# A change to a kernel

A Trainium2 kernel in Tile. Each change is traced through the code before it is run; then its result is given, and at the end why.

## The inputs

From the reference program:

~~~python
D_MODEL = 1024
BATCH = 1
SEQ = 512
DEPTH = 2
DEC_BATCH = 1
DEC_SEQ = 512
PAST_LEN = 128
PLE_DIM = 256
GRID_W = 64
N_BRANCH = 4
BRANCH_W = D_MODEL // 2
RET_HEADS = 4
RET_QK = BRANCH_W // (2 * RET_HEADS)
RET_V = BRANCH_W // RET_HEADS
RET_CHUNK = 128
ROPE_BASE = 10000.0
NAT_HEADS = 8
NAT_HD = BRANCH_W // NAT_HEADS
NAT_WIN_ROWS = 8
NAT_WIN_COLS = 16
LRU_BLOCKS = 8
LRU_BW = BRANCH_W // LRU_BLOCKS
LRU_CONV = 4
LRU_C = 8.0
HGRN_HEADS = 4
HGRN_DK = BRANCH_W // HGRN_HEADS
HGRN_DV = BRANCH_W // HGRN_HEADS
HGRN_CHUNK = 32
EPS = 1e-6
IN_SPLIT_SIZES = (
    RET_HEADS * RET_QK, RET_HEADS * RET_QK, RET_HEADS * RET_V, BRANCH_W,
    BRANCH_W, BRANCH_W, BRANCH_W, BRANCH_W,
    BRANCH_W, BRANCH_W,
    HGRN_HEADS * HGRN_DK, HGRN_HEADS * HGRN_DK, HGRN_HEADS * HGRN_DK,
    HGRN_HEADS * HGRN_DV, BRANCH_W,
)
W_IN = sum(IN_SPLIT_SIZES)
IN_SPLIT_POINTS = tuple(int(c) for c in np.cumsum(IN_SPLIT_SIZES)[:-1])
F32 = jnp.float32
~~~

The reference program's inputs, by name, type and shape:

~~~text
x_prompt: float32 [1, 512, 1024]
x_sample: float32 [1, 512, 1024]
p_prompt: float32 [2, 1, 512, 256]
p_sample: float32 [2, 1, 512, 256]
norm_mix: float32 [2, 1024]
w_in: float32 [2, 1024, 7168]
ret_decay_logit: float32 [2, 2, 4]
nat_rpb: float32 [2, 8, 15, 31]
lru_conv_w: float32 [2, 4, 512]
lru_conv_b: float32 [2, 512]
lru_wa: float32 [2, 2, 8, 64, 64]
lru_ba: float32 [2, 2, 512]
lru_wx: float32 [2, 2, 8, 64, 64]
lru_bx: float32 [2, 2, 512]
lru_lambda: float32 [2, 2, 512]
hgrn_lb_logits: float32 [2, 2, 512]
hgrn_norm: float32 [2, 512]
w_branch: float32 [2, 4, 512, 1024]
w_merge: float32 [2, 4, 1024, 1024]
w_out: float32 [2, 1024, 1024]
ple_norm: float32 [2, 1024]
w_ple_gate: float32 [2, 1024, 1024]
w_ple_proj: float32 [2, 256, 1024]
final_norm: float32 [1024]
~~~

## The kernel

This version passes the check below. Parts that the changes do not touch are left out, as marked.

~~~python
import itertools
from contextlib import ExitStack
import numpy as np
import concourse.bass as bass
import concourse.tile as tile
from concourse import bacc, mybir
from concourse.bass_utils import run_bass_kernel_spmd
F32 = mybir.dt.float32
F32R = mybir.dt.float32r
U8 = mybir.dt.uint8
AF = mybir.ActivationFunctionType
ALU = mybir.AluOpType
AX = mybir.AxisListType
PSUM = bass.MemoryType.PSUM
DRAM = bass.MemoryType.DRAM
P = 128
T = 512
DM = 1024
KD = 8
DEPTH = 2
EPS = 1e-6
END = object()
SPLIT = np.cumsum([0, 256, 256, 512, 512, 512, 512, 512, 512, 512, 512, 512, 512, 512, 512, 512])
(C_RQ, C_RK, C_RV, C_RG, C_NQ, C_NK, C_NV, C_NG, C_LX, C_LG, C_HQ, C_HFF, C_HFB, C_HI, C_HG) = [
    int(c) for c in SPLIT[:-1]]
# ... lines 26 to 59 left out
UNITS = unit_list()
UIDX = {u: i for i, u in enumerate(UNITS)}
NU = len(UNITS)
VOFF = {}
_n = 0
for _l in range(DEPTH):
    for _name, _w in (("mix", 8), ("ple", 8), ("gain", 4), ("cw", 16), ("cb", 4), ("ba", 8), ("bx", 8)):
        VOFF[(_name, _l)] = _n
        _n += _w
VOFF["fin"] = _n
_n += 8
VOFF["sp"] = _n
_n += 32
VOFF["lb"] = _n
_n += 16
NVEC = _n
class Trunk:
    def __init__(self, ctx, tc, io, order, dbg=None):
        self.tc = tc
        self.nc = tc.nc
        self.io = io
        self.order = order
        self.dbg = dbg or {}
        self.sb = ctx.enter_context(tc.tile_pool(name="sb", bufs=1))
        self.ps = ctx.enter_context(tc.tile_pool(name="ps", bufs=1, space=PSUM))
        self.dr = ctx.enter_context(tc.tile_pool(name="dr", bufs=1, space=DRAM))
    def s2(self, name):
        return self.sb.tile([P, T], F32, tag="s2", name=name, bufs=9)
    def k4(self, name, dt=F32):
        return self.sb.tile([P, 2, T], dt, tag="k4", name=name, bufs=16)
    def flat(self, name, w):
        return self.k4(name)[:].rearrange("p a t -> p (a t)")[:, 0:w]
    def b8(self, name, dt=F32):
        return self.sb.tile([P, 4, T], dt, tag="b8", name=name, bufs=5)
    def m2(self, name):
        return self.sb.tile([P, T], F32, tag="m2", name=name, bufs=8)
    def tiny(self, name, w=4):
        return self.sb.tile([P, w], F32, tag=f"tiny{w}", name=name, bufs=6)
    def mm(self, name):
        return self.ps.tile([P, T], F32, tag="mm", name=name, bufs=4)
    def co(self, name):
        return self.ps.tile([P, T], F32, tag="co", name=name, bufs=4)
    @staticmethod
    def view(t, off, dims):
        ap = t[:] if not isinstance(t, bass.AP) else t
        return bass.AP(ap.tensor, ap.offset + off, [list(ap.ap[0])] + [list(d) for d in dims])
    def setup(self):
        nc, sb, io = self.nc, self.sb, self.io
        def const(name, shape, src):
            t = sb.tile(shape, F32, tag=name, name=name)
            nc.sync.dma_start(out=t, in_=src)
            return t
        self.vec = const("vec", [P, NVEC], io["vec"])
        self.ident = const("ident", [P, P], io["ident"])
        self.cmask = const("cmask", [P, 3, 32], io["cmask"])
        lv = self.flat("lvf", 5 * P).rearrange("p (a t) -> p a t", t=P)
        nc.sync.dma_start(out=lv, in_=io["lvl"])
        self.lvl = sb.tile([P, 5, P], U8, tag="lvl", name="lvl")
        nc.gpsimd.tensor_copy(self.lvl, lv)
        self.ones = sb.tile([P, 1], F32, tag="ones", name="ones")
        nc.vector.memset(self.ones, 1.0)
        self.mhalf = sb.tile([P, 4], F32, tag="mhalf", name="mhalf")
        nc.vector.memset(self.mhalf, -0.5)
        V = nc.vector
        vec = self.vec
        def keep(name, w):
            return sb.tile([P, w], F32, tag=name, name=name)
        x = vec[:, VOFF["sp"]:VOFF["sp"] + 32]
        sp = self.sp = keep("spv", 32)
        ax, u, s, q = keep("sp_a", 32), keep("sp_u", 32), keep("sp_s", 32), keep("sp_q", 32)
        V.tensor_scalar(out=ax, in0=x, scalar1=-1.0, scalar2=None, op0=ALU.mult)
        V.tensor_tensor(out=ax, in0=ax, in1=x, op=ALU.max)
        nc.scalar.activation(u, ax, AF.Exp, scale=-1.0)
        V.tensor_scalar_add(s, u, 2.0)
        V.reciprocal(s, s)
        V.tensor_mul(s, s, u)
        V.tensor_mul(u, s, s)
        V.tensor_scalar(out=q, in0=u, scalar1=2.0 / 17.0, scalar2=None, op0=ALU.mult)
        for n in range(7, 0, -1):
            V.scalar_tensor_tensor(out=q, in0=q, scalar=2.0 / (2 * n + 1), in1=u, op0=ALU.add, op1=ALU.mult)
        V.scalar_tensor_tensor(out=q, in0=q, scalar=2.0, in1=s, op0=ALU.add, op1=ALU.mult)
        V.tensor_scalar(out=sp, in0=x, scalar1=-1.0, scalar2=0.0, op0=ALU.mult, op1=ALU.max)
        V.tensor_add(sp, sp, q)
        self.cA = keep("cA", 16)
        V.tensor_scalar(out=self.cA, in0=sp[:, 0:16], scalar1=-4.0, scalar2=None, op0=ALU.mult)
        self.lgam = keep("lgam", 16)
        V.tensor_scalar(out=self.lgam, in0=sp[:, 16:32], scalar1=-1.0, scalar2=None, op0=ALU.mult)
        lo = VOFF["lb"]
        a0, a1 = vec[:, lo:lo + 8], vec[:, lo + 8:lo + 16]
        mx, e0, e1, rs, lb = keep("lb_m", 8), keep("lb_e0", 8), keep("lb_e1", 8), keep("lb_r", 8), keep("lb_v", 16)
        V.tensor_tensor(out=mx, in0=a0, in1=a1, op=ALU.max)
        V.tensor_sub(e0, a0, mx)
        V.tensor_sub(e1, a1, mx)
        nc.scalar.activation(e0, e0, AF.Exp)
        nc.scalar.activation(e1, e1, AF.Exp)
        V.tensor_add(rs, e0, e1)
        V.reciprocal(rs, rs)
# ... lines 157 to 162 left out
        V.tensor_scalar(out=self.fa, in0=lb, scalar1=-0.5, scalar2=0.5, op0=ALU.mult, op1=ALU.add)
        V.tensor_scalar(out=self.fb, in0=lb, scalar1=0.5, scalar2=0.5, op0=ALU.mult, op1=ALU.add)
        V.tensor_scalar(out=self.ka, in0=self.fa, scalar1=0.5, scalar2=None, op0=ALU.mult)
        V.tensor_scalar(out=self.nka, in0=self.fa, scalar1=-0.5, scalar2=None, op0=ALU.mult)
# ... lines 167 to 171 left out
        self.hh = sb.tile([P, KD, T], F32R, tag="hh", name="hh")
        self.hl = sb.tile([P, KD, T], F32R, tag="hl", name="hl")
        self.R = [sb.tile([P, 4], F32, tag=f"R{g}", name=f"R{g}") for g in range(2)]
        self.bd = sb.tile([P, 16, 64], F32, tag="bd", name="bd")
    def vcol(self, name, l, i):
        o = (VOFF[name] if l is None else VOFF[(name, l)]) + i
        return self.vec[:, o:o + 1]
    def split(self, src, hi, lo, scale=1.0):
        nc = self.nc
        nc.scalar.activation(hi, src, AF.Copy, scale=scale)
        if scale == 1.0:
            nc.vector.tensor_sub(lo, src, hi.bitcast(F32))
        else:
            nc.vector.scalar_tensor_tensor(out=lo, in0=src, scalar=scale, in1=hi.bitcast(F32), op0=ALU.mult,
                                           op1=ALU.subtract)
    def weights(self, l, unit):
        nc, sb = self.nc, self.sb
        i = UIDX[unit]
        raw = sb.tile([P, DM], F32, tag="wr", name=f"wr{i}", bufs=3)
        nc.sync.dma_start(out=raw, in_=self.io["wu"][l, i])
        hi = sb.tile([P, DM], F32R, tag="wh", name=f"wh{i}", bufs=2)
        lo = sb.tile([P, DM], F32R, tag="wl", name=f"wl{i}", bufs=2)
        self.split(raw, hi[:], lo[:])
        return hi, lo
    def mm3(self, out, wh, wl, xh, xl, start, stop):
        t = self.nc.tensor
        t.matmul(out, lhsT=wh, rhs=xh, start=start, stop=False)
        t.matmul(out, lhsT=wh, rhs=xl, start=False, stop=False)
        t.matmul(out, lhsT=wl, rhs=xh, start=False, stop=stop)
    def ztile(self, l, unit, xh=None, xl=None, bank=None):
        wh, wl = self.weights(l, unit)
        ps = (bank or self.mm)("z")
# ... lines 204 to 210 left out
    def vproj(self, l, base, out):
        ps = [self.mm(f"v{c}") for c in range(4)]
        for q in range(4):
            wh, wl = self.weights(l, ("v", base, q))
            for kk in range(2):
                k = 2 * q + kk
                w = slice(512 * kk, 512 * kk + 512)
                for c in range(4):
                    t = slice(128 * c, 128 * c + 128)
                    self.mm3(ps[c], self.hh[:, k, t], self.hl[:, k, t], wh[:, w], wl[:, w], k == 0, k == KD - 1)
                if k < KD - 1:
                    yield
        V = self.b8("V")
        for c in range(4):
            self.nc.scalar.activation(V[:, c], ps[c], AF.Copy)
        out["V"] = V
        yield
    def rcol(self, sq, n, r):
        nc = self.nc
        c1 = self.co("ss")
        for c in range(4):
            nc.tensor.matmul(c1[:, c:c + 1], lhsT=sq[:, 128 * c:128 * c + 128], rhs=self.ones, start=True, stop=True)
        ms = self.tiny("ms")
        nc.vector.tensor_scalar(out=ms, in0=c1[:, 0:4], scalar1=1.0 / n, scalar2=EPS, op0=ALU.mult, op1=ALU.add)
        nc.gpsimd.tensor_tensor(out=r, in0=ms, in1=self.mhalf, op=ALU.pow)
    def rrow(self, r):
        c2 = self.co("rr")
        for c in range(4):
            self.nc.tensor.matmul(c2[:, 128 * c:128 * c + 128], lhsT=r[:, c:c + 1].to_broadcast([P, P]),
                                  rhs=self.ident, start=True, stop=True)
        return c2
    def rinv(self, sq, n):
        r = self.tiny("rt")
        self.rcol(sq, n, r)
        return self.rrow(r)
    def sumsq(self, acc, x, first, eng=None):
        nc = self.nc
        if first:
            nc.scalar.activation(acc, x, AF.Square)
        else:
            s = self.s2("sq")
            nc.scalar.activation(s, x, AF.Square)
            (eng or nc.gpsimd).tensor_tensor(out=acc, in0=acc, in1=s, op=ALU.add)
    def whole(self, gen):
        try:
            while True:
                next(gen)
        except StopIteration as e:
            return e.value
    def silu2(self, l, unit, name):
        nc = self.nc
        ps = self.whole(self.ztile(l, unit, bank=self.co))
        th = self.s2("th")
        nc.scalar.activation(th, ps, AF.Tanh, scale=0.5)
        g = self.s2(name)
        nc.vector.scalar_tensor_tensor(out=g, in0=th, scalar=1.0, in1=ps, op0=ALU.add, op1=ALU.mult)
        return g
    def finish_head(self, o, gate, gain, name, out):
        nc = self.nc
        sq = self.s2("osq")
        nc.scalar.activation(sq, o, AF.Square)
        t = self.s2("ot")
        if gain is None:
            nc.vector.tensor_mul(t, o, gate)
        else:
            nc.vector.scalar_tensor_tensor(out=t, in0=o, scalar=gain, in1=gate, op0=ALU.mult, op1=ALU.mult)
        yield
        r = self.tiny("rt")
        self.rcol(sq, 128, r)
        yield
        nc.vector.tensor_mul(t, t, self.rrow(r))
        out.append(self.out_pair(t, name))
        yield
    def out_pair(self, t, name):
        b = self.k4("bo" + name, F32R)
        self.split(t, b[:, 0], b[:, 1], 0.5)
        return b
    def x_src(self, g, l, m):
        return self.io["xT"][g, m] if l == 0 else self.x1[g][m]
    def norm_input(self, g, eng=None):
        acc = self.s2("acc")
        for m in range(8):
            x = self.s2("xin")
            self.nc.sync.dma_start(out=x, in_=self.io["xT"][g, m])
            self.sumsq(acc, x, m == 0, eng)
            yield
        self.rcol(acc, DM, self.R[g])
        yield
    def make_h(self, g, l):
        nc = self.nc
        r = self.rrow(self.R[g])
        for k in range(KD):
            x = self.s2("xh")
            nc.sync.dma_start(out=x, in_=self.x_src(g, l, k))
            nc.vector.scalar_tensor_tensor(out=x, in0=x, scalar=self.vcol("mix", l, k), in1=r, op0=ALU.mult,
                                           op1=ALU.mult)
            self.split(x, self.hh[:, k], self.hl[:, k])
            yield
    def d_proj(self, l, n, out):
        nc = self.nc
        q = self.silu2(l, ("z", C_HQ + 128 * n), "q2")
        yield
        f = self.k4("f")
        K = self.k4("K")
        for i, base in ((1, C_HFF), (0, C_HFB)):
            z = yield from self.ztile(l, ("z", base + 128 * n))
            th = self.s2("th")
            nc.scalar.activation(th, z, AF.Tanh, scale=0.5)
            c = 8 * l + 4 * (1 - i) + n
# ... lines 320 to 323 left out
            if i == 0:
                Q = self.k4("Q")
# ... lines 326 to 331 left out
    def hat(self, t, m, b0, size):
        return self.view(t, b0, [[2 * m, size // (2 * m)], [T + m, 2], [1, m]])
    def d_hat(self, K, m):
        kc = self.s2("kc")
        self.nc.scalar.activation(self.view(kc, 0, [[2 * m, T // (2 * m)], [m, 2], [1, m]]), self.hat(K, m, 0, T),
                                  AF.Copy)
        return kc
    def d_low(self, bank, col, kf, qf):
        for b in range(16):
            r0 = 32 * (b % 4)
            self.nc.tensor.matmul(bank[r0:r0 + 32, col + 32 * (b // 4):col + 32 * (b // 4) + 32], lhsT=kf(32 * b),
                                  rhs=qf(32 * b), start=True, stop=True, tile_position=(0, r0))
    def d_core(self, l, n, st, V, out):
        Q, f, K, q, ks, kc = st[n]
        nc = self.nc
        view = self.view
        AT = self.b8("AT")
        ac = self.sb.tile([P, P], F32, tag="ac", name="ac", bufs=2)
        bank = self.co("by")
        self.d_low(bank, 0, lambda o: ks[:, o:o + 32], lambda o: q[:, o:o + 32])
        m = 1
        while m <= 256:
            if m == 8:
                bank = self.co("bx")
            if m <= 16:
                self.d_low(bank, {1: 128, 2: 256, 4: 384, 8: 0, 16: 128}[m], lambda o: kc[:, o:o + 32],
                           lambda o: self.hat(Q, m, o, 32))
            elif m == 32:
                for b in range(8):
                    r0 = 64 * (b % 2)
                    c0 = 256 + 64 * (b // 2)
                    nc.tensor.matmul(bank[r0:r0 + 64, c0:c0 + 64], lhsT=kc[:, 64 * b:64 * b + 64],
                                     rhs=self.hat(Q, m, 64 * b, 64), start=True, stop=True, tile_position=(0, r0))
            elif m == 64:
                c64 = self.co("c64")
                for c in range(4):
                    nc.tensor.matmul(c64[:, 128 * c:128 * c + 128], lhsT=kc[:, 128 * c:128 * c + 128],
                                     rhs=self.hat(Q, m, 128 * c, 128), start=True, stop=True)
            elif m == 128:
                c128 = self.co("c128")
                for c in range(4):
                    d = c % 2
                    o = c ^ 1
                    nc.tensor.matmul(c128[:, 128 * c:128 * c + 128], lhsT=K[:, d, 128 * c:128 * c + 128],
                                     rhs=Q[:, 1 - d, 128 * o:128 * o + 128], start=True, stop=True)
            else:
                c256 = [self.co("c256") for _ in range(2)]
                for half in range(2):
                    for i in range(2):
                        c = 2 * half + i
                        nc.tensor.matmul(c256[half][:, 256 * i:256 * i + 256],
                                         lhsT=K[:, half, 128 * c:128 * c + 128],
                                         rhs=Q[:, 1 - half, 256 * (1 - half):256 * (1 - half) + 256], start=True,
                                         stop=True)
            if m < 256:
                n2 = T // (2 * m)
                full = [[T + m, 2], [2 * m, n2], [1, m]]
                qv, kv = view(Q, 0, full), view(K, 0, full)
                tq = view(f, 1, [[T - 1, 2], [2, n2], [0, m]])
                tk = view(f, T + 1, [[-(T + 1), 2], [2, n2], [0, m]])
                nc.gpsimd.tensor_tensor(out=kv, in0=kv, in1=tk, op=ALU.mult)
                nc.vector.tensor_tensor(out=qv, in0=qv, in1=tq, op=ALU.mult)
                if m < 64:
                    kc = self.d_hat(K, 2 * m)
                if m < 128:
                    nc.vector.tensor_tensor(out=f[:, :, 0:n2], in0=view(f, 0, [[T, 2], [2, n2]]),
                                            in1=view(f, 1, [[T, 2], [2, n2]]), op=ALU.mult)
            if m == 4:
                nc.scalar.activation(ac, bank[:, 0:128], AF.Copy)
                for i in range(3):
                    nc.vector.copy_predicated(ac, self.lvl[:, i], bank[:, 128 * i + 128:128 * i + 256])
            elif m == 32:
                for i in range(2):
                    nc.vector.copy_predicated(ac, self.lvl[:, 3 + i], bank[:, 128 * i:128 * i + 128])
                for r in range(2):
                    p = slice(64 * r, 64 * r + 64)
                    nc.scalar.activation(view(AT[p], 64 * r, [[T + 128, 4], [1, 64]]),
                                         bank[p, 256:512].rearrange("p (c t) -> p c t", t=64), AF.Copy)
                for r in range(4):
                    p = slice(32 * r, 32 * r + 32)
                    nc.scalar.activation(view(AT[p], 32 * r, [[T + 128, 4], [1, 32]]),
                                         ac[p].rearrange("p (c t) -> p c t", t=32), AF.Copy)
            elif m == 64:
                for r in range(2):
                    p = slice(64 * r, 64 * r + 64)
                    nc.scalar.activation(view(AT[p], 64 - 64 * r, [[T + 128, 4], [1, 64]]),
                                         view(c64[p], 64 - 64 * r, [[128, 4], [1, 64]]), AF.Copy)
            elif m == 128:
                nc.scalar.activation(view(AT, 128, [[2 * T + 256, 2], [T - 128, 2], [1, 128]]),
                                     c128[:].rearrange("p (a b t) -> p a b t", b=2, t=128), AF.Copy)
            elif m == 256:
                for half in range(2):
                    nc.scalar.activation(AT[:, 2 * half:2 * half + 2, 256 * (1 - half):256 * (1 - half) + 256],
                                         c256[half][:].rearrange("p (a t) -> p a t", t=256), AF.Copy)
            m *= 2
            yield
        gate = self.silu2(l, ("z", C_HG + 128 * n), "G")
        yield
        o = self.co("do")
        for c in range(4):
            nc.tensor.matmul(o, lhsT=V[:, c, 128 * n:128 * n + 128], rhs=AT[:, c], start=c == 0, stop=c == 3)
        yield from self.finish_head(o, gate, self.vcol("gain", l, n), f"d{n}", out)
    def a_proj(self, l, out):
        nc = self.nc
        yield from self.vproj(l, C_RV, out)
        cs = self.k4("cs")
        nc.sync.dma_start(out=cs[:, 0], in_=self.io["cos"])
        nc.sync.dma_start(out=cs[:, 1], in_=self.io["sin"])
        for nm, base, scale in (("q", C_RQ, 1.0), ("k", C_RK, 0.125)):
            raw = self.k4("raw")
            for i in range(2):
                z = yield from self.ztile(l, ("z", base + 128 * i))
                nc.scalar.activation(raw[:, i], z, AF.Copy, scale=scale)
                if i == 0:
                    yield
            sw = self.k4("sw")
            for b in range(4):
                nc.sync.dma_start(out=sw[32 * b:32 * b + 32], in_=raw[32 * (b ^ 1):32 * (b ^ 1) + 32])
            for i in range(2):
                nc.vector.tensor_mul(raw[:, i], raw[:, i], cs[:, 0])
                nc.gpsimd.tensor_mul(sw[:, i], sw[:, i], cs[:, 1])
                nc.vector.tensor_add(raw[:, i], raw[:, i], sw[:, i])
            out[nm] = raw
            yield
    def a_core(self, l, st, out):
        V, q, k = st["V"], st["q"], st["k"]
        for n in range(4):
            yield from self.a_head(l, n, V, q, k, out)
    def a_head(self, l, n, V, q, k, out):
        nc = self.nc
        dist = self.flat("dist", 896)
        nc.sync.dma_start(out=dist, in_=self.io["dist"])
        band = self.flat("band", 896)
        c0, c1 = 8 * l + n, 8 * l + 4 + n
        nc.vector.tensor_scalar(out=band, in0=dist, scalar1=self.lgam[:, c0:c0 + 1], scalar2=None, op0=ALU.mult)
        nc.vector.scalar_tensor_tensor(out=band, in0=dist, scalar=self.sp[:, 16 + c1:17 + c1], in1=band,
                                       op0=ALU.mult, op1=ALU.min)
        nc.scalar.activation(band, band, AF.Exp)
        nc.gpsimd.tensor_add(band[:, 384:512], band[:, 384:512], self.ident)
        yield
        S = self.b8("S")
        p0 = 64 * (n % 2)
        kt, qt = k[p0:p0 + 64, n // 2], q[p0:p0 + 64, n // 2]
        for c in range(4):
            ps = self.co("as")
            nc.tensor.matmul(ps, lhsT=kt[:, 128 * c:128 * c + 128], rhs=qt, start=True, stop=True)
            nc.vector.tensor_mul(S[:, c], ps, band[:, 384 - 128 * c:896 - 128 * c])
            if c == 1:
                yield
        gate = self.silu2(l, ("z", C_RG + 128 * n), "G")
        yield
        o = self.co("ao")
        for c in range(4):
            nc.tensor.matmul(o, lhsT=V[:, c, 128 * n:128 * n + 128], rhs=S[:, c], start=c == 0, stop=c == 3)
        yield from self.finish_head(o, gate, None, f"a{n}", out)
    def b_proj(self, l, out):
        nc = self.nc
        yield from self.vproj(l, C_NV, out)
        V = out["V"]
        vs = self.dr.tile([8, 64, T], F32, tag="vs", name="vs", bufs=2)
        nc.sync.dma_start(out=vs[:].rearrange("(c a) b f -> (a b) c f", a=2), in_=V)
        vsrc = []
        for b, ks in enumerate((0, 8, 24, 32)):
            if b % 2 == 0:
                t = self.b8("vb")
            for hf in range(2):
                nc.sync.dma_start(out=t[:, 2 * (b % 2) + hf], in_=vs[4 * hf:4 * hf + 4, ks:ks + 32, :])
            vsrc.append([t[:, 2 * (b % 2)], t[:, 2 * (b % 2) + 1]])
        out["v"] = vsrc
        for nm, base, scale in (("q", C_NQ, 0.125), ("k", C_NK, 1.0)):
            out[nm] = []
            for i in range(4):
                if i % 2 == 0:
                    out[nm].append(self.k4("nqk"))
                z = yield from self.ztile(l, ("z", base + 128 * i))
                d = out[nm][i // 2][:, i % 2]
                if nm == "q":
                    nc.scalar.activation(d.rearrange("p (b r i) -> p r b i", b=4, i=16),
                                         z[:].rearrange("p (r b i) -> p r b i", b=4, i=16), AF.Copy, scale=scale)
                else:
                    nc.scalar.activation(d, z, AF.Copy, scale=scale)
                yield
    def b_soft(self, l, h, q, k):
# ... lines 515 to 523 left out
        p0 = 64 * (h % 2)
        qh = q[h // 4][p0:p0 + 64, (h // 2) % 2]
        kh = k[h // 4][p0:p0 + 64, (h // 2) % 2].rearrange("p (r c) -> p r c", c=64)
        S = self.k4("S")
# ... lines 528 to 545 left out
    def b_turn(self, S, pr):
        pt = self.co("bt")
        for i in range(4):
            self.nc.tensor.transpose(pt[:, 128 * i:128 * i + 128],
                                     S[:, 2 * pr + i // 2, 128 * (i % 2):128 * (i % 2) + 128], self.ident)
        t = self.s2("pt")
        self.nc.scalar.activation(t, pt, AF.Copy)
        return t
    def b_val(self, o, pair, pr, pts, vsrc):
        for i in range(2):
            b = 2 * pr + i
            for hf in range(2):
                for e in range(2):
                    h = 2 * pair + e
                    self.nc.tensor.matmul(o[64 * e:64 * e + 64, 128 * b:128 * b + 128],
                                          lhsT=vsrc[b][hf][:, 64 * h:64 * h + 64],
                                          rhs=pts[e][:, 256 * i + 128 * hf:256 * i + 128 * hf + 128], start=hf == 0,
                                          stop=hf == 1, tile_position=(0, 64 * e))
    def b_pair(self, l, pair, Ss, vsrc, out):
        nc = self.nc
        p0 = [self.b_turn(Ss[e], 0) for e in range(2)]
# ... lines 567 to 571 left out
        gate = self.silu2(l, ("z", C_NG + 128 * pair), "G")
# ... lines 573 to 578 left out
        yield
    def b_core(self, l, st, out):
        q, k, v = st["q"], st["k"], st["v"]
        done = object()
        prev = iter(())
        for pair in range(4):
# ... lines 585 to 593 left out
    def c_proj(self, l, out):
# ... lines 595 to 597 left out
        X = self.b8("X")
# ... lines 599 to 633 left out
        nc.scalar.activation(u, u, AF.Sqrt, scale=-0.25)
        nc.gpsimd.tensor_mul(ix, ix, u)
        gate = self.silu2(l, ("z", C_LG + 128 * t), "G")
# ... lines 637 to 675 left out
    def w_out(self, g, l, out):
        nc = self.nc
        xh, xl = [t[:, 0] for t in self.mhl], [t[:, 1] for t in self.mhl]
        acc = out["acc"] = self.s2("acc")
        out["x"], out["h"] = [], []
        for m in range(8):
# ... lines 682 to 696 left out
            yield
    def p_load(self, g, l, st):
        nc = self.nc
        st["p"] = []
# ... lines 701 to 706 left out
    def ple(self, g, l, st):
# ... lines 708 to 726 left out
        for m in range(8):
# ... lines 728 to 737 left out
            if l < DEPTH - 1:
                self.x1[g][m] = self.dr.tile([P, T], F32, tag=f"x{g}_{m}", name=f"x{g}_{m}")
                nc.sync.dma_start(out=self.x1[g][m], in_=xs[m])
            yield
        st["acc2"] = acc
    def close(self, g, l, st):
        nc = self.nc
        if l < DEPTH - 1:
# ... lines 746 to 754 left out
    def show(self, name, bo):
        if name in self.dbg:
            for n in range(4):
                for i in range(2):
                    self.nc.sync.dma_start(out=self.dbg[name][n, i], in_=bo[n][:, i].bitcast(F32))
    @staticmethod
    def mix(dense, *sides):
        credit = [0.0] * len(sides)
        for _ in dense:
            for i, (gen, rate) in enumerate(sides):
                credit[i] += rate
                while credit[i] >= 1.0:
                    credit[i] -= 1.0
                    next(gen, None)
    @staticmethod
    def drain(*gens):
        for g in gens:
            for _ in g:
                pass
    def layer(self, g, l, nxt, prev):
        chain = itertools.chain
        sa, sb_, sc, sd = {}, {}, {}, {}
        a, b, c, d, dst = [], [], [], [], []
        self.mg, self.mhl = [None] * 8, [None] * 8
        self.mix(self.b_proj(l, sb_), (prev, 0.5))
        self.drain(prev)
        bcore = self.b_core(l, sb_, b)
        self.mix(self.a_proj(l, sa), (bcore, 1.0))
        self.mix(chain(self.vproj(l, C_HI, sd), self.c_proj(l, sc)), (bcore, 1.4))
        self.drain(bcore)
        self.show("B", b)
        acore = self.a_core(l, sa, a)
        self.mix(self.d_proj(l, 0, dst), (acore, 1.0))
        ccore = chain(*[self.c_tile(l, t, sc["X"], c) for t in range(4)])
        dcore = [self.d_core(l, n, dst, sd["V"], d) for n in range(4)]
        self.mix(self.merge(l, 1, b, True, False), (acore, 1.0), (dcore[0], 0.35))
        self.drain(acore)
        self.show("A", a)
        self.mix(self.d_proj(l, 1, dst), (dcore[0], 1.0), (ccore, 0.5))
        self.mix(self.merge(l, 0, a, False, False), (chain(dcore[0], dcore[1]), 0.7), (ccore, 0.5))
        self.mix(self.d_proj(l, 2, dst), (chain(dcore[0], dcore[1]), 1.0), (ccore, 0.5))
        self.drain(dcore[0], ccore)
        self.show("C", c)
        self.mix(self.d_proj(l, 3, dst), (dcore[1], 1.0), (dcore[2], 0.5))
        self.mix(self.merge(l, 2, c, False, False), (chain(dcore[1], dcore[2]), 1.0), (dcore[3], 0.7))
        self.drain(*dcore)
        self.show("D", d)
        self.drain(self.merge(l, 3, d, False, True))
        st = {}
        self.p_load(g, l, st)
        side = iter(()) if nxt is None else self.make_h(*nxt)
        self.mix(self.w_out(g, l, st), (side, 0.5))
        self.drain(side)
        self.drain(self.ple(g, l, st))
        return self.close(g, l, st)
    def run(self):
        self.x1 = {0: [None] * 8, 1: [None] * 8}
        self.setup()
        gs = sorted({g for g, l in self.order})
        self.drain(self.norm_input(gs[0], self.nc.vector))
        self.drain(self.make_h(*self.order[0]))
        prev = itertools.chain(*[self.norm_input(g) for g in gs[1:]])
        for i, (g, l) in enumerate(self.order):
            prev = self.layer(g, l, self.order[i + 1] if i + 1 < len(self.order) else None, prev)
        self.drain(prev)
def _pack_unit(w, l, u):
    if u[0] == "z":
        return w["w_in"][l][:, u[1]:u[1] + 128].reshape(8, 128, 128).transpose(1, 0, 2)
    if u[0] == "v":
        return w["w_in"][l][256 * u[2]:256 * u[2] + 256, u[1]:u[1] + 512].reshape(2, 128, 512).transpose(1, 0, 2)
    if u[0] == "br":
        return w["w_branch"][l, u[1]][:, 256 * u[2]:256 * u[2] + 256].reshape(4, 128, 2, 128).transpose(1, 2, 0, 3)
    if u[0] == "pp":
        return w["w_ple_proj"][l][:, 512 * u[1]:512 * u[1] + 512].reshape(2, 128, 4, 128).transpose(1, 2, 0, 3)
    src = {"mg": lambda: w["w_merge"][l, u[1]], "wo": lambda: w["w_out"][l], "pg": lambda: w["w_ple_gate"][l]}[u[0]]()
    return src[:, 128 * u[-1]:128 * u[-1] + 128].reshape(8, 128, 128).transpose(1, 0, 2)
def _arrays(w):
# ... lines 832 to 841 left out
    vec = np.zeros((P, NVEC), f)
    def put(off, arr):
        arr = np.asarray(arr).reshape(-1, P).T
        vec[:, off:off + arr.shape[1]] = arr
    for l in range(DEPTH):
        put(VOFF[("mix", l)], w["norm_mix"][l])
        put(VOFF[("ple", l)], w["ple_norm"][l])
        put(VOFF[("gain", l)], w["hgrn_norm"][l])
        put(VOFF[("cw", l)], w["lru_conv_w"][l].reshape(4, 4, P).transpose(1, 0, 2))
        put(VOFF[("cb", l)], w["lru_conv_b"][l])
        put(VOFF[("ba", l)], w["lru_ba"][l])
        put(VOFF[("bx", l)], w["lru_bx"][l])
        put(VOFF["sp"] + 8 * l, w["lru_lambda"][l])
        put(VOFF["lb"] + 8 * l, w["hgrn_lb_logits"][l])
        vec[:, VOFF["sp"] + 16 + 8 * l:VOFF["sp"] + 24 + 8 * l] = w["ret_decay_logit"][l].reshape(1, 8)
    put(VOFF["fin"], w["final_norm"])
    a["vec"] = vec
    a["rpb"] = np.pad(w["nat_rpb"], ((0, 0), (0, 0), (0, 0), (16, 16)))[:, :, ::-1, ::-1]
    lru = np.stack([w["lru_wa"], w["lru_wx"]], axis=2)
    a["lru"] = lru.reshape(DEPTH, 4, 4, 2, 64, 64).transpose(0, 3, 4, 1, 2, 5).reshape(DEPTH, 2, 64, 16, 64)
    a["ident"] = np.eye(P, dtype=f)
    inv = np.power(f(10000.0), -(np.arange(32, dtype=f) / f(32))).astype(f)
    ang = np.arange(T, dtype=f)[None, :] * inv[:, None]
    cos, sin = np.cos(ang.astype(np.float64)).astype(f), np.sin(ang.astype(np.float64)).astype(f)
    a["cos"] = np.tile(cos, (4, 1))
    a["sin"] = np.concatenate([-sin, sin, -sin, sin])
    a["dist"] = (np.arange(896)[None, :] - 384 - np.arange(P)[:, None]).astype(f)
    s, t = np.arange(P)[:, None] % 32, np.arange(P)[None, :] % 32
    a["lvl"] = np.stack([((s // m) ^ 1) == (t // m) for m in (1, 2, 4, 8, 16)], axis=1).astype(f)
    i, j = np.arange(P)[:, None] % 16, np.arange(32)[None, :]
    cm = []
    for b, ks in ((0, 0), (1, 8), (3, 32)):
        ws = np.clip(16 * b + i - 8, 0, 48)
        cm.append(np.where((ks + j >= ws) & (ks + j < ws + 16), 0.0, -1e30))
    a["cmask"] = np.stack(cm, axis=1).astype(f)
    return {k: np.ascontiguousarray(v) for k, v in a.items()}
def build(nc, arrays, order=((0, 0), (1, 0), (0, 1), (1, 1)), dbg=()):
    io = {k: nc.dram_tensor(k, v.shape, mybir.dt.from_np(v.dtype), kind="ExternalInput").ap()
          for k, v in arrays.items()}
    io["yT"] = nc.dram_tensor("yT", (2, 8, P, T), F32, kind="ExternalOutput").ap()
    d = {k: nc.dram_tensor("dbg" + k, (4, 2, P, T), F32, kind="ExternalOutput").ap() for k in dbg}
# ... lines 883 to 886 left out
def kernel(**inputs):
    w = {k: np.asarray(v) for k, v in inputs.items()}
    arrays = _arrays(w)
    nc = bacc.Bacc("TRN2", target_bir_lowering=False, num_devices=1)
    build(nc, arrays)
    r = run_bass_kernel_spmd(nc, [arrays], core_ids=[0])
    y = r.results[0]["yT"].reshape(2, DM, T)
    return (np.ascontiguousarray(y[0].T)[None], np.ascontiguousarray(y[1].T)[None])
~~~

## The check

Each version is built for the chip and then run in the instruction-level simulator with its race detector on. The run must end, and the outputs must be finite and agree with the reference within bounds. A version can fail by a data race, a semaphore race, a deadlock, NaN or inf, wrong values, a read of memory that it has not written, or a refusal by the build. The simulator fills memory that was never written with NaN and refuses most reads of bytes that still belong to an earlier tile. Tile gives a tile its slot at its first write; tiles of one tag take their slots in the order in which the code first writes them, while other ready work may be reordered; a deadlock over slots is found when the kernel is built. The race detector takes semaphore waits and drains, with what follows from them, as order. Queue order serves between TensorE's matmuls and transposes, except in the row-tile case below; on another engine it does not order a compute instruction's write after an earlier compute instruction's read, whatever the distance. It also counts as data races, when nothing orders them, two engines on one PSUM bank and 32-partition quadrant, reads included; two matmuls from different row tiles of one tiling mode into one bank and quadrant; and two Pool instructions in which different Q7 cores both read or both write the same 16 partitions, the cores being counted from each operand's start partition. A wait on an engine's compute instruction covers its earlier compute instructions. Most reads of SBUF or PSUM bytes last written under another tensor's name are refused, padding included.

## Change 1, to the kernel above

~~~diff
--- before.py
+++ after.py
@@ -69,7 +69,7 @@
 VOFF["fin"] = _n
 _n += 8
 VOFF["sp"] = _n
-_n += 32
+_n += 40
 VOFF["lb"] = _n
 _n += 16
 NVEC = _n
@@ -84,9 +84,9 @@
         self.ps = ctx.enter_context(tc.tile_pool(name="ps", bufs=1, space=PSUM))
         self.dr = ctx.enter_context(tc.tile_pool(name="dr", bufs=1, space=DRAM))
     def s2(self, name):
-        return self.sb.tile([P, T], F32, tag="s2", name=name, bufs=9)
+        return self.sb.tile([P, T], F32, tag="s2", name=name, bufs=11)
     def k4(self, name, dt=F32):
-        return self.sb.tile([P, 2, T], dt, tag="k4", name=name, bufs=16)
+        return self.sb.tile([P, 2, T], dt, tag="k4", name=name, bufs=14)
     def flat(self, name, w):
         return self.k4(name)[:].rearrange("p a t -> p (a t)")[:, 0:w]
     def b8(self, name, dt=F32):
@@ -112,6 +112,7 @@
         self.vec = const("vec", [P, NVEC], io["vec"])
         self.ident = const("ident", [P, P], io["ident"])
         self.cmask = const("cmask", [P, 3, 32], io["cmask"])
+        self.ktab = const("ktab", [P, 16], io["ktab"])
         lv = self.flat("lvf", 5 * P).rearrange("p (a t) -> p a t", t=P)
         nc.sync.dma_start(out=lv, in_=io["lvl"])
         self.lvl = sb.tile([P, 5, P], U8, tag="lvl", name="lvl")
@@ -124,9 +125,9 @@
         vec = self.vec
         def keep(name, w):
             return sb.tile([P, w], F32, tag=name, name=name)
-        x = vec[:, VOFF["sp"]:VOFF["sp"] + 32]
-        sp = self.sp = keep("spv", 32)
-        ax, u, s, q = keep("sp_a", 32), keep("sp_u", 32), keep("sp_s", 32), keep("sp_q", 32)
+        x = vec[:, VOFF["sp"]:VOFF["sp"] + 40]
+        sp = self.sp = keep("spv", 40)
+        ax, u, s, q = keep("sp_a", 40), keep("sp_u", 40), keep("sp_s", 40), keep("sp_q", 40)
         V.tensor_scalar(out=ax, in0=x, scalar1=-1.0, scalar2=None, op0=ALU.mult)
         V.tensor_tensor(out=ax, in0=ax, in1=x, op=ALU.max)
         nc.scalar.activation(u, ax, AF.Exp, scale=-1.0)
@@ -142,8 +143,13 @@
         V.tensor_add(sp, sp, q)
         self.cA = keep("cA", 16)
         V.tensor_scalar(out=self.cA, in0=sp[:, 0:16], scalar1=-4.0, scalar2=None, op0=ALU.mult)
-        self.lgam = keep("lgam", 16)
-        V.tensor_scalar(out=self.lgam, in0=sp[:, 16:32], scalar1=-1.0, scalar2=None, op0=ALU.mult)
+        self.lgam = keep("lgam", 24)
+        V.tensor_scalar(out=self.lgam, in0=sp[:, 16:40], scalar1=-1.0, scalar2=None, op0=ALU.mult)
+        self.kdec = keep("kdec", 16)
+        V.tensor_mul(self.kdec, self.lgam[:, 0:16], self.ktab)
+        nc.scalar.activation(self.kdec, self.kdec, AF.Exp)
+        self.gdec = keep("gdec", 8)
+        nc.scalar.activation(self.gdec, self.lgam[:, 16:24], AF.Exp, scale=128.0)
         lo = VOFF["lb"]
         a0, a1 = vec[:, lo:lo + 8], vec[:, lo + 8:lo + 16]
         mx, e0, e1, rs, lb = keep("lb_m", 8), keep("lb_e0", 8), keep("lb_e1", 8), keep("lb_r", 8), keep("lb_v", 16)
@@ -287,21 +293,31 @@
         return b
     def x_src(self, g, l, m):
         return self.io["xT"][g, m] if l == 0 else self.x1[g][m]
-    def norm_input(self, g, eng=None):
+    def norm_input(self, g, eng=None, keep=None):
         acc = self.s2("acc")
+        if keep is not None:
+            for m in range(8):
+                keep.append(self.m2("x"))
+                self.nc.scalar.dma_start(out=keep[m], in_=self.io["xT"][g, m])
         for m in range(8):
-            x = self.s2("xin")
-            self.nc.sync.dma_start(out=x, in_=self.io["xT"][g, m])
+            if keep is not None:
+                x = keep[m]
+            else:
+                x = self.s2("xin")
+                self.nc.sync.dma_start(out=x, in_=self.io["xT"][g, m])
             self.sumsq(acc, x, m == 0, eng)
             yield
         self.rcol(acc, DM, self.R[g])
         yield
-    def make_h(self, g, l):
+    def make_h(self, g, l, kept=None):
         nc = self.nc
         r = self.rrow(self.R[g])
         for k in range(KD):
-            x = self.s2("xh")
-            nc.sync.dma_start(out=x, in_=self.x_src(g, l, k))
+            if kept:
+                x = kept[k]
+            else:
+                x = self.s2("xh")
+                nc.sync.dma_start(out=x, in_=self.x_src(g, l, k))
             nc.vector.scalar_tensor_tensor(out=x, in0=x, scalar=self.vcol("mix", l, k), in1=r, op0=ALU.mult,
                                            op1=ALU.mult)
             self.split(x, self.hh[:, k], self.hl[:, k])
@@ -345,12 +361,12 @@
         Q, f, K, q, ks, kc = st[n]
         nc = self.nc
         view = self.view
-        AT = self.b8("AT")
+        AT = self.s2("AT")
         ac = self.sb.tile([P, P], F32, tag="ac", name="ac", bufs=2)
         bank = self.co("by")
         self.d_low(bank, 0, lambda o: ks[:, o:o + 32], lambda o: q[:, o:o + 32])
         m = 1
-        while m <= 256:
+        while m <= 64:
             if m == 8:
                 bank = self.co("bx")
             if m <= 16:
@@ -367,35 +383,17 @@
                 for c in range(4):
                     nc.tensor.matmul(c64[:, 128 * c:128 * c + 128], lhsT=kc[:, 128 * c:128 * c + 128],
                                      rhs=self.hat(Q, m, 128 * c, 128), start=True, stop=True)
-            elif m == 128:
-                c128 = self.co("c128")
-                for c in range(4):
-                    d = c % 2
-                    o = c ^ 1
-                    nc.tensor.matmul(c128[:, 128 * c:128 * c + 128], lhsT=K[:, d, 128 * c:128 * c + 128],
-                                     rhs=Q[:, 1 - d, 128 * o:128 * o + 128], start=True, stop=True)
-            else:
-                c256 = [self.co("c256") for _ in range(2)]
-                for half in range(2):
-                    for i in range(2):
-                        c = 2 * half + i
-                        nc.tensor.matmul(c256[half][:, 256 * i:256 * i + 256],
-                                         lhsT=K[:, half, 128 * c:128 * c + 128],
-                                         rhs=Q[:, 1 - half, 256 * (1 - half):256 * (1 - half) + 256], start=True,
-                                         stop=True)
-            if m < 256:
-                n2 = T // (2 * m)
-                full = [[T + m, 2], [2 * m, n2], [1, m]]
-                qv, kv = view(Q, 0, full), view(K, 0, full)
-                tq = view(f, 1, [[T - 1, 2], [2, n2], [0, m]])
-                tk = view(f, T + 1, [[-(T + 1), 2], [2, n2], [0, m]])
-                nc.gpsimd.tensor_tensor(out=kv, in0=kv, in1=tk, op=ALU.mult)
-                nc.vector.tensor_tensor(out=qv, in0=qv, in1=tq, op=ALU.mult)
-                if m < 64:
-                    kc = self.d_hat(K, 2 * m)
-                if m < 128:
-                    nc.vector.tensor_tensor(out=f[:, :, 0:n2], in0=view(f, 0, [[T, 2], [2, n2]]),
-                                            in1=view(f, 1, [[T, 2], [2, n2]]), op=ALU.mult)
+            n2 = T // (2 * m)
+            full = [[T + m, 2], [2 * m, n2], [1, m]]
+            qv, kv = view(Q, 0, full), view(K, 0, full)
+            tq = view(f, 1, [[T - 1, 2], [2, n2], [0, m]])
+            tk = view(f, T + 1, [[-(T + 1), 2], [2, n2], [0, m]])
+            nc.gpsimd.tensor_tensor(out=kv, in0=kv, in1=tk, op=ALU.mult)
+            nc.vector.tensor_tensor(out=qv, in0=qv, in1=tq, op=ALU.mult)
+            if m < 64:
+                kc = self.d_hat(K, 2 * m)
+            nc.vector.tensor_tensor(out=f[:, :, 0:n2], in0=view(f, 0, [[T, 2], [2, n2]]),
+                                    in1=view(f, 1, [[T, 2], [2, n2]]), op=ALU.mult)
             if m == 4:
                 nc.scalar.activation(ac, bank[:, 0:128], AF.Copy)
                 for i in range(3):
@@ -405,31 +403,53 @@
                     nc.vector.copy_predicated(ac, self.lvl[:, 3 + i], bank[:, 128 * i:128 * i + 128])
                 for r in range(2):
                     p = slice(64 * r, 64 * r + 64)
-                    nc.scalar.activation(view(AT[p], 64 * r, [[T + 128, 4], [1, 64]]),
+                    nc.scalar.activation(view(AT[p], 64 * r, [[128, 4], [1, 64]]),
                                          bank[p, 256:512].rearrange("p (c t) -> p c t", t=64), AF.Copy)
                 for r in range(4):
                     p = slice(32 * r, 32 * r + 32)
-                    nc.scalar.activation(view(AT[p], 32 * r, [[T + 128, 4], [1, 32]]),
+                    nc.scalar.activation(view(AT[p], 32 * r, [[128, 4], [1, 32]]),
                                          ac[p].rearrange("p (c t) -> p c t", t=32), AF.Copy)
             elif m == 64:
                 for r in range(2):
                     p = slice(64 * r, 64 * r + 64)
-                    nc.scalar.activation(view(AT[p], 64 - 64 * r, [[T + 128, 4], [1, 64]]),
+                    nc.scalar.activation(view(AT[p], 64 - 64 * r, [[128, 4], [1, 64]]),
                                          view(c64[p], 64 - 64 * r, [[128, 4], [1, 64]]), AF.Copy)
-            elif m == 128:
-                nc.scalar.activation(view(AT, 128, [[2 * T + 256, 2], [T - 128, 2], [1, 128]]),
-                                     c128[:].rearrange("p (a b t) -> p a b t", b=2, t=128), AF.Copy)
-            elif m == 256:
-                for half in range(2):
-                    nc.scalar.activation(AT[:, 2 * half:2 * half + 2, 256 * (1 - half):256 * (1 - half) + 256],
-                                         c256[half][:].rearrange("p (a t) -> p a t", t=256), AF.Copy)
             m *= 2
             yield
+        KT = self.k4("KT")
+        for d in range(2):
+            pt = self.co("kt")
+            for i in range(3):
+                c = (i, 3 - i)[d]
+                nc.tensor.transpose(pt[:, 128 * i:128 * i + 128], K[:, d, 128 * c:128 * c + 128], self.ident)
+            nc.scalar.activation(KT[:, d, 0:384], pt[:, 0:384], AF.Copy)
+        yield
+        St = self.k4("St")
+        for d in range(2):
+            ps = self.co("ks")
+            for i in range(3):
+                c = (i, 3 - i)[d]
+                nc.tensor.matmul(ps[:, 128 * i:128 * i + 128], lhsT=KT[:, d, 128 * i:128 * i + 128],
+                                 rhs=V[:, c, 128 * n:128 * n + 128], start=True, stop=True)
+            nc.scalar.activation(St[:, d, 0:128], ps[:, 0:128], AF.Copy)
+            for i in range(1, 3):
+                c = (i, 3 - i)[d]
+                nc.vector.scalar_tensor_tensor(out=St[:, d, 128 * i:128 * i + 128],
+                                               in0=St[:, d, 128 * i - 128:128 * i], scalar=f[:, 1 - d, c:c + 1],
+                                               in1=ps[:, 128 * i:128 * i + 128], op0=ALU.mult, op1=ALU.add)
+        yield
         gate = self.silu2(l, ("z", C_HG + 128 * n), "G")
         yield
         o = self.co("do")
         for c in range(4):
-            nc.tensor.matmul(o, lhsT=V[:, c, 128 * n:128 * n + 128], rhs=AT[:, c], start=c == 0, stop=c == 3)
+            t = slice(128 * c, 128 * c + 128)
+            nc.tensor.matmul(o[:, t], lhsT=V[:, c, 128 * n:128 * n + 128], rhs=AT[:, t], start=True, stop=False)
+            if c > 0:
+                nc.tensor.matmul(o[:, t], lhsT=St[:, 0, 128 * c - 128:128 * c], rhs=Q[:, 1, t], start=False,
+                                 stop=c == 3)
+            if c < 3:
+                nc.tensor.matmul(o[:, t], lhsT=St[:, 1, 128 * (2 - c):128 * (3 - c)], rhs=Q[:, 0, t], start=False,
+                                 stop=True)
         yield from self.finish_head(o, gate, self.vcol("gain", l, n), f"d{n}", out)
     def a_proj(self, l, out):
         nc = self.nc
@@ -453,37 +473,98 @@
                 nc.vector.tensor_add(raw[:, i], raw[:, i], sw[:, i])
             out[nm] = raw
             yield
+    def a_tables(self, l, out):
+        nc = self.nc
+        dist = self.s2("dist")
+        nc.sync.dma_start(out=dist[:, 0:256], in_=self.io["dist"])
+        band, qd = self.s2("band"), self.s2("qd")
+        for n in range(4):
+            c0, c1 = 8 * l + n, 8 * l + 4 + n
+            b = band[:, 128 * n:128 * n + 128]
+            nc.vector.tensor_scalar(out=b, in0=dist[:, 0:128], scalar1=self.lgam[:, c0:c0 + 1], scalar2=None,
+                                    op0=ALU.mult)
+            nc.vector.scalar_tensor_tensor(out=b, in0=dist[:, 0:128], scalar=self.sp[:, 16 + c1:17 + c1], in1=b,
+                                           op0=ALU.mult, op1=ALU.min)
+            c = 16 + 4 * l + n
+            nc.scalar.activation(qd[:, 128 * n:128 * n + 128], dist[:, 128:256], AF.Exp, scale=self.lgam[:, c:c + 1])
+        nc.scalar.activation(band, band, AF.Exp)
+        b = band[:].rearrange("p (n t) -> p n t", t=P)
+        nc.gpsimd.tensor_tensor(out=b, in0=b, in1=self.ident[:].unsqueeze(1).to_broadcast([P, 4, P]), op=ALU.add)
+        out["band"], out["qd"] = band, qd
     def a_core(self, l, st, out):
         V, q, k = st["V"], st["q"], st["k"]
-        for n in range(4):
-            yield from self.a_head(l, n, V, q, k, out)
-    def a_head(self, l, n, V, q, k, out):
-        nc = self.nc
-        dist = self.flat("dist", 896)
-        nc.sync.dma_start(out=dist, in_=self.io["dist"])
-        band = self.flat("band", 896)
-        c0, c1 = 8 * l + n, 8 * l + 4 + n
-        nc.vector.tensor_scalar(out=band, in0=dist, scalar1=self.lgam[:, c0:c0 + 1], scalar2=None, op0=ALU.mult)
-        nc.vector.scalar_tensor_tensor(out=band, in0=dist, scalar=self.sp[:, 16 + c1:17 + c1], in1=band,
-                                       op0=ALU.mult, op1=ALU.min)
-        nc.scalar.activation(band, band, AF.Exp)
-        nc.gpsimd.tensor_add(band[:, 384:512], band[:, 384:512], self.ident)
-        yield
-        S = self.b8("S")
-        p0 = 64 * (n % 2)
-        kt, qt = k[p0:p0 + 64, n // 2], q[p0:p0 + 64, n // 2]
+        self.a_tables(l, st)
+        for pair in range(2):
+            yield from self.a_pair(l, pair, st, out)
+    def a_pair(self, l, pair, st, out):
+        nc = self.nc
+        V, q, k, band, qd = st["V"], st["q"][:, pair], st["k"][:, pair], st["band"], st["qd"]
+        chunks = "p (c t) -> p c t"
+        qq, kk = self.k4("qq"), self.k4("kk")
+        for e in range(2):
+            for d in range(2):
+                nc.sync.dma_start(out=qq[64 * d:64 * d + 64, e], in_=q[64 * e:64 * e + 64])
+        pt = self.co("at")
         for c in range(4):
+            nc.tensor.transpose(pt[:, 128 * c:128 * c + 128], k[:, 128 * c:128 * c + 128], self.ident)
+        for e in range(2):
+            n = 2 * pair + e
+            for d in range(2):
+                col = 8 * l + 4 * d + n
+                nc.scalar.activation(self.view(kk, T * e + 64 * d, [[128, 4], [1, 64]]),
+                                     self.view(pt, 64 * e, [[128, 4], [1, 64]]), AF.Copy,
+                                     scale=self.kdec[:, col:col + 1])
+            x = qq[:, e].rearrange(chunks, t=P)
+            nc.gpsimd.tensor_tensor(out=x, in0=x, in1=qd[:, 128 * n:128 * n + 128].unsqueeze(1).to_broadcast([P, 4, P]),
+                                    op=ALU.mult)
+        yield
+        S = []
+        for e in range(2):
+            n = 2 * pair + e
+            r = slice(64 * e, 64 * e + 64)
             ps = self.co("as")
-            nc.tensor.matmul(ps, lhsT=kt[:, 128 * c:128 * c + 128], rhs=qt, start=True, stop=True)
-            nc.vector.tensor_mul(S[:, c], ps, band[:, 384 - 128 * c:896 - 128 * c])
-            if c == 1:
-                yield
-        gate = self.silu2(l, ("z", C_RG + 128 * n), "G")
-        yield
-        o = self.co("ao")
-        for c in range(4):
-            nc.tensor.matmul(o, lhsT=V[:, c, 128 * n:128 * n + 128], rhs=S[:, c], start=c == 0, stop=c == 3)
-        yield from self.finish_head(o, gate, None, f"a{n}", out)
+            for c in range(4):
+                t = slice(128 * c, 128 * c + 128)
+                nc.tensor.matmul(ps[:, t], lhsT=k[r, t], rhs=q[r, t], start=True, stop=True)
+            s = self.s2("S")
+            nc.vector.tensor_tensor(out=s[:].rearrange(chunks, t=P), in0=ps[:].rearrange(chunks, t=P),
+                                    in1=band[:, 128 * n:128 * n + 128].unsqueeze(1).to_broadcast([P, 4, P]),
+                                    op=ALU.mult)
+            S.append(s)
+        yield
+        sts = []
+        for e in range(2):
+            n = 2 * pair + e
+            ps = self.co("al")
+            for c in range(4):
+                t = slice(128 * c, 128 * c + 128)
+                nc.tensor.matmul(ps[:, t], lhsT=kk[:, e, t], rhs=V[:, c, 128 * n:128 * n + 128], start=True, stop=True)
+            s = self.s2("St")
+            nc.gpsimd.memset(s[0:64, 0:128], 0.0)
+            nc.gpsimd.memset(s[64:128, 384:512], 0.0)
+            for r, seq in ((slice(0, 64), (0, 1, 2)), (slice(64, 128), (3, 2, 1))):
+                step = 1 if r.start == 0 else -1
+                for i, c in enumerate(seq):
+                    o = s[r, 128 * (c + step):128 * (c + step) + 128]
+                    x = ps[r, 128 * c:128 * c + 128]
+                    if i == 0:
+                        nc.scalar.activation(o, x, AF.Copy)
+                    else:
+                        nc.vector.scalar_tensor_tensor(out=o, in0=s[r, 128 * c:128 * c + 128],
+                                                       scalar=self.gdec[r, 4 * l + n:4 * l + n + 1], in1=x,
+                                                       op0=ALU.mult, op1=ALU.add)
+            sts.append(s)
+        yield
+        for e in range(2):
+            n = 2 * pair + e
+            gate = self.silu2(l, ("z", C_RG + 128 * n), "G")
+            yield
+            o = self.co("ao")
+            for c in range(4):
+                t = slice(128 * c, 128 * c + 128)
+                nc.tensor.matmul(o[:, t], lhsT=V[:, c, 128 * n:128 * n + 128], rhs=S[e][:, t], start=True, stop=False)
+                nc.tensor.matmul(o[:, t], lhsT=sts[e][:, t], rhs=qq[:, e, t], start=False, stop=True)
+            yield from self.finish_head(o, gate, None, f"a{n}", out)
     def b_proj(self, l, out):
         nc = self.nc
         yield from self.vproj(l, C_NV, out)
@@ -811,8 +892,9 @@
         self.x1 = {0: [None] * 8, 1: [None] * 8}
         self.setup()
         gs = sorted({g for g, l in self.order})
-        self.drain(self.norm_input(gs[0], self.nc.vector))
-        self.drain(self.make_h(*self.order[0]))
+        kept = []
+        self.drain(self.norm_input(gs[0], self.nc.vector, kept))
+        self.drain(self.make_h(*self.order[0], kept))
         prev = itertools.chain(*[self.norm_input(g) for g in gs[1:]])
         for i, (g, l) in enumerate(self.order):
             prev = self.layer(g, l, self.order[i + 1] if i + 1 < len(self.order) else None, prev)
@@ -853,7 +935,10 @@
         put(VOFF[("bx", l)], w["lru_bx"][l])
         put(VOFF["sp"] + 8 * l, w["lru_lambda"][l])
         put(VOFF["lb"] + 8 * l, w["hgrn_lb_logits"][l])
-        vec[:, VOFF["sp"] + 16 + 8 * l:VOFF["sp"] + 24 + 8 * l] = w["ret_decay_logit"][l].reshape(1, 8)
+        o = VOFF["sp"] + 16
+        vec[:, o + 8 * l:o + 8 + 8 * l] = w["ret_decay_logit"][l].reshape(1, 8)
+        vec[:64, o + 16 + 4 * l:o + 20 + 4 * l] = w["ret_decay_logit"][l, 0]
+        vec[64:, o + 16 + 4 * l:o + 20 + 4 * l] = w["ret_decay_logit"][l, 1]
     put(VOFF["fin"], w["final_norm"])
     a["vec"] = vec
     a["rpb"] = np.pad(w["nat_rpb"], ((0, 0), (0, 0), (0, 0), (16, 16)))[:, :, ::-1, ::-1]
@@ -865,7 +950,9 @@
     cos, sin = np.cos(ang.astype(np.float64)).astype(f), np.sin(ang.astype(np.float64)).astype(f)
     a["cos"] = np.tile(cos, (4, 1))
     a["sin"] = np.concatenate([-sin, sin, -sin, sin])
-    a["dist"] = (np.arange(896)[None, :] - 384 - np.arange(P)[:, None]).astype(f)
+    r, c = np.arange(P)[:, None], np.arange(P)[None, :]
+    a["dist"] = np.stack([c - r, np.where(r < 64, c + 1, P - c)], axis=1).astype(f)
+    a["ktab"] = np.where(np.arange(16)[None, :] % 8 < 4, P - 1 - r, r).astype(f)
     s, t = np.arange(P)[:, None] % 32, np.arange(P)[None, :] % 32
     a["lvl"] = np.stack([((s // m) ^ 1) == (t // m) for m in (1, 2, 4, 8, 16)], axis=1).astype(f)
     i, j = np.arange(P)[:, None] % 16, np.arange(32)[None, :]
~~~

### Trace

1. Hunks in order.
- `VOFF["sp"]` block 32→40 columns.
- s2 bufs 9→11, k4 bufs 16→14.
- New const `ktab`; `sp` 40 wide, `lgam` 24, new `kdec`, `gdec`.
- `norm_input` keeps eight m2 tiles, loaded from the ScalarE queue; `make_h` reuses them.
- `d_core`: AT becomes s2, levels stop at m=64; KT, St (k4), banks "kt", "ks"; chunked `o`.
- New `a_tables` (dist, band, qd in s2) and `a_pair` (qq, kk k4; S, St s2; banks "at", "as", "al", "ao").
- `run` passes `kept`.
- Host: `vec`, `dist`, `ktab`.

2. Constants. Host offset o = sp+16; the new columns o+16+4l..o+20+4l are sp columns 32..39, so `lgam` 16..23. `c = 16 + 4 * l + n` and `gdec[r, 4*l+n]` both index that range. `kdec` column `8*l+4*d+n` matches `ktab`: P-1-r for d=0, r for d=1. SBUF per partition: s2 +4 KiB, k4 −8 KiB, a net fall.

3. Is the `dist` DMA legal? The host array is now [128, 2, 128] through `np.stack(..., axis=1)`. The destination `dist[:, 0:256]` is [128, 256]. Both hold 256 contiguous elements per partition. The Trainium skill does not say whether the builder demands equal rank, so this is a residual refusal risk. Only columns 0:256 are read afterwards.

4. Kept tiles. Eight m2 tiles fill bufs=8. `sumsq` reads them, then `make_h` scales them in place and `split` reads them; these are plain tile dependencies. Both generators are drained before `layer`, so the slots free before later m2 users. Those users lie in `merge`/`w_out`, which are left out.

5. `d_core` AT coverage, per 128-column chunk.
- m=32 writes partitions 0:64 × columns 0:64 and 64:128 × 64:128, then overwrites the 32-diagonals from `ac`.
- m=64 writes 0:64 × 64:128 and 64:128 × 0:64.
- Step 128 with count 4 reaches at most 384+127 = 511. Every byte is written.

6. `d_core` states. After m=64, n2=4, so `f[:, :, 0:4]` holds chunk products.
- The old m=128 level paired `K[:, d]` of chunk c=0 (d=0) with `Q[:, 1]` of chunk 1: forward is K0 with Q1.
- For the f row: `tk` d=0 has offset T+1, i.e. f row 1, odd blocks, applied to K row 0 even blocks. The forward decay is row 1, which equals `f[:, 1 - d]` at d=0.
- Forward: St0[0]=K0ᵀV0, St0[1]=St0[0]·f[1,1]+K1ᵀV1, St0[2] uses f[1,2]. Chunk c reads St0[c−1].
- Backward: c=3,2,1 for i=0,1,2. Output c=2 reads index 0 (chunk 3) and c=0 reads index 2.
- Columns 0:384 are written and read in KT, pt, ps and St.
- St partitions are the key dimension, as are f and Q.

7. PSUM flags in `o`. Chunk c+1's `start=True` clears the bank's bits. The Trainium skill (PSUM) states that matmuls start and complete in program order and that `first_mm` clears bits, not data. Chunk c's group is already closed, so its sums stay. All these matmuls have K=128.

8. ScalarE and VectorE on one bank. In "ks" and "al" the ScalarE copy writes the state block that the first `scalar_tensor_tensor` reads as `in0`, which orders them. In "al", ScalarE's read of partitions 64:128 and VectorE's reads of 0:64 are in different quadrants.

9. Row tiles. `k[r, t]` for e=0 starts at partition 0 and for e=1 at partition 64. Each e takes its own `self.co("as")` and all four matmuls in a tile share a row tile. Could a reused slot join them? Reuse waits on the previous tile's VectorE read, which followed its matmuls.

10. Pool pair: `memset(s[0:64, 0:128])` and `memset(s[64:128, 384:512])`. Counted from each start partition, both use cores 0..3, but they write disjoint partitions, so no 16-partition group is shared.
- Does the second conflict with a neighbour? Partitions 64..79 of `s` are written by core 0 under that counting, where a full-width Pool instruction uses core 4.
- For e=1 the memsets repeat the mapping of e=0 on another tile.
- The `qq` multiplies and the `band` add touch other tiles, so no bytes are shared.
- A previous Pool writer of the same slot is ordered by the release.
- The rule names partitions, not bytes; a reading across tensors would flag this if nothing orders the two instructions. That is the main uncertainty.

11. Coverage of `s` ("St"). Rows 0:64 get chunk 0 from the memset and chunks 1,2,3 from seq (0,1,2). Rows 64:128 get chunk 3 from the memset and chunks 2,1,0. `in0`, `scalar=gdec[r]` and `out` share a start partition, and `in1` is in PSUM.

12. Retention arithmetic.
- Forward pair with distance 128(c−c')+t−s: the key gives γ^(127−s), the query γ^(t+1), each middle chunk γ^128. For c−c'=1 the exponent is 128+t−s.
- Backward: s + (128−t), also correct.
- `kk` columns 64d hold head e's transposed keys, so the output partitions 64d match the `qq` rows 64d.
- `band` keeps the min and the identity add of the old diagonal block `384:512`.
- `qq` and `kk` are fully written over e, d.

13. PSUM co slots, bufs=4. "at", "as", "al", "kt" and "ks" are consumed within their own segment. Held across yields in `d_core` and `a_pair`: `by`/`bx` per dcore and `o` for one yield of `finish_head`. With three dcores interleaved, `by` frees at m=4 before `bx`. Holding is no larger than before, since c128 and c256 are gone.

14. s2 slots, bufs=11, during acore. Long-lived: band, qd, S×2, St×2, gate, sq, t = 9.
- During `d_proj(l,0)` add q, ks, kc of `st[0]`; the tag of ks is in a left-out line, `q` and `kc` are visibly s2.
- acore has 3 + 2×(1+3) = 11 steps per pair. `d_proj(0)` yields at least once plus two ztiles.
- During `merge(1)`, dcore[0] holds AT plus kc, with the old and new kc briefly together; q and ks are released after m=1's `d_low`.
- The peak at `finish_head` in pair 1: band and qd have had their last reads, leaving at most S×2, St×2, gate, sq, t = 7, plus kc = 8, plus transients. That fits.
- In pair 0: 9 plus q, kc = 11, one more if ks is s2. S[0] and sts[0] are released by the `o` matmuls, which precede `sq`, so the real peak drops by 2. The `th` moment holds 6+th+gate+3 = 11, which just fits.
- The temporaries of `merge` are left out, so the full total cannot be formed.

15. k4 slots, bufs=14. Late phase: three dcores hold Q, f, K (9), plus four C outputs = 13 until `merge(2)` consumes them, plus D outputs, KT and St.
- dcore[1] is advanced at rates 0.7 and 1.0 earlier and has 7+3+3 = 13 steps, so it is largely finished before `d_proj(3)`.
- Then the count is 6 (dcore 2, 3) + 4 C + 2 D = 12, plus KT and St = 14, and K frees after the transposes.
- This is tight, and the yield counts of `ztile` and `merge` are left out.

16. Weighing. Indices, coverage, PSUM flags and arithmetic all close. No printed line gives a certain fault. Slot pressure on s2 and k4 is near its limit, which makes a deadlock the likeliest alternative, followed by the DMA rank question. The riskiest new access is the offset Pool write `nc.gpsimd.memset(s[64:128, 384:512], 0.0)`. Against its partner `s[0:64, 0:128]` it is closed, since the two cover disjoint partitions; its neighbours stay the uncertainty of step 10. The forecast is a pass, with moderate confidence.

Verdict before the run: it passes the check (chance of passing: 58 in 100).

### Result

The version passed the check.

## Why change 1 passed

A near version failed with a data race:

~~~text
PsumBankConflict: PSUM bank conflict (core 0): PE WRITE(ao_2003) and the earlier PE WRITE(ao_2003) both use PSUM bank 1, partitions 0-31, and nothing orders them: the earlier instruction is PE instruction #1058 and engine PE is only synchronized with PE instructions through #1008. PSUM collision: two Tensor Engine matmuls from different row tiles (stationary operands at SBUF partitions 64 and 0, tiling mode 64x128) write the same PSUM bank quadrant (partitions 0-127 and 0-127) without ordering. The PE array runs different row tiles of one tiling mode concurrently; on trn2 this is NRT error 1004 (PSUM_COLLISION) at 4 or more fp32 columns per matmul and silently wrong sums at 1-2 columns.
[cut]
~~~

From that version to this one:

~~~diff
--- before.py
+++ after.py
@@ -541,4 +541,6 @@
                 nc.tensor.matmul(ps[:, t], lhsT=kk[:, e, t], rhs=V[:, c, 128 * n:128 * n + 128], start=True, stop=True)
             s = self.s2("St")
+            nc.gpsimd.memset(s[0:64, 0:128], 0.0)
+            nc.gpsimd.memset(s[64:128, 384:512], 0.0)
             for r, seq in ((slice(0, 64), (0, 1, 2)), (slice(64, 128), (3, 2, 1))):
                 step = 1 if r.start == 0 else -1
@@ -562,6 +564,5 @@
                 t = slice(128 * c, 128 * c + 128)
                 nc.tensor.matmul(o[:, t], lhsT=V[:, c, 128 * n:128 * n + 128], rhs=S[e][:, t], start=True, stop=False)
-                r = (slice(64, 128), slice(0, 128), slice(0, 128), slice(0, 64))[c]
-                nc.tensor.matmul(o[:, t], lhsT=sts[e][r, t], rhs=qq[r, e, t], start=False, stop=True)
+                nc.tensor.matmul(o[:, t], lhsT=sts[e][:, t], rhs=qq[:, e, t], start=False, stop=True)
             yield from self.finish_head(o, gate, None, f"a{n}", out)
     def b_proj(self, l, out):
~~~

The exposed place is the "ao" bank in `a_pair`. Chunk 0 has no forward state and chunk 3 no backward state. The near version skipped the empty halves with `r = (slice(64, 128), slice(0, 128), slice(0, 128), slice(0, 64))[c]`. Its state matmuls at c=0 and c=3 thus had 64-row stationary operands at partitions 64 and 0, both writing partitions 0-127 of one tile `o`. That is the message's pair: `ao_2003` twice, partitions 64 and 0, mode 64x128.

The deciding rule is the check's: queue order serves between TensorE's matmuls and transposes, except between two matmuls from different row tiles of one tiling mode into one bank and quadrant. The Trainium skill (PSUM) agrees with the message: different row tiles of one tiling mode on one bank and quadrant raise error 1004 at four or more fp32 columns. Each of these writes has 128. Five full-height matmuls lie between the two; whether they separate the pair on the chip is not run.

This version uses `lhsT=sts[e][:, t], rhs=qq[:, e, t]`, 128 rows for every chunk, so `o` sees one row tile. The wider read needs `memset(s[0:64, 0:128], 0.0)` and `memset(s[64:128, 384:512], 0.0)`, the two blocks the recurrence never writes. Against finite `qq` they add zero. The remaining 64-row matmuls of `a_pair`, `lhsT=k[r, t]`, take one `self.co("as")` tile per `e`.

The trace in hindsight. The pass was forecast without singling out the real risk: step 9 tested row tiles only on "as", and step 16 ranked the memset's Pool cores riskiest. Step 11 (coverage of `s`) and step 7's "K=128" carry the result.

Step 13 is false in "`o` for one yield of `finish_head`": both reads of `o`, into `sq` and `t`, precede the first `yield`, so it is held across none. Step 14 names the wrong call for `q` and `ks`: the `d_low` before the loop reads them, while m=1's reads `kc` and `Q`.

The result settles, for the build and the simulator, the `dist` DMA rank (3), the Pool pair (10) and the slot counts (14, 15). Steps 4, 14 and 15 rested on left-out lines; step 15's progress of `dcore[1]` was a guess, since its rates 0.7 and 1.0 belong to `chain(dcore[0], dcore[1])`, which finishes `dcore[0]` first.

To carry over. When a change slices a matmul's operands to part of the partitions, list the start partition and height of every stationary operand that writes each PSUM tile. Two different row tiles of one mode on one bank and quadrant must be ordered by a wait or an explicit drain, or avoided, for example with separate tiles or with full-height operands whose unused blocks are written with zeros first.
